# A change to a kernel

A Trainium2 kernel in raw Bass. Each change is traced through the code before it is run; then its result is given, and at the end why.

## The inputs

From the reference program:

~~~python
D_MODEL = 1024
BATCH = 1
SEQ = 256
DEPTH = 1
DEC_BATCH = 8
DEC_SEQ = 1
PAST_LEN = 2048
PAGE_SIZE = 128
D_RNN = D_MODEL
RNN_HEADS = 16
RNN_BLOCK = D_RNN // RNN_HEADS
CONV_W = 4
RG_C = 8.0
SSD_EXPAND = 2
D_INNER = SSD_EXPAND * D_MODEL
SSD_HEAD_DIM = 64
SSD_HEADS = D_INNER // SSD_HEAD_DIM
SSD_GROUPS = 4
HEADS_PER_GROUP = SSD_HEADS // SSD_GROUPS
D_STATE = 128
SSD_CONV_DIM = D_INNER + 2 * SSD_GROUPS * D_STATE
CHUNK = 128
N_EXPERTS = 32
TOP_K = 4
D_EXPERT = D_MODEL
SWIGLU_LIMIT = 7.0
SWIGLU_ALPHA = 1.702
EXPERT_BLOCK = 128
EPS = 1e-6
IN_SPLITS = (D_RNN,
             2 * D_RNN,
             2 * D_RNN + D_INNER,
             2 * D_RNN + D_INNER + SSD_CONV_DIM,
             2 * D_RNN + D_INNER + SSD_CONV_DIM + SSD_HEADS,
             2 * D_RNN + D_INNER + SSD_CONV_DIM + SSD_HEADS + D_MODEL)
N_IN = IN_SPLITS[-1] + D_MODEL
kernel_name = 'hybrid_rglru_ssd_moe_step'
~~~

The reference program's inputs, by name, type and shape:

~~~text
x_prompt: float32 [1, 256, 1024]
x_sample: float32 [8, 1, 1024]
state_lru_conv: float32 [1, 8, 3, 1024]
state_lru_h: float32 [1, 8, 1024]
state_ssd_conv: float32 [1, 8, 3, 3072]
state_ssd: float32 [1, 8, 32, 64, 128]
norm_mix: float32 [1, 1024]
w_in: float32 [1, 1024, 9248]
conv_lru_w: float32 [1, 4, 1024]
conv_lru_b: float32 [1, 1024]
w_rg: float32 [1, 16, 64, 64]
b_rg: float32 [1, 16, 64]
w_ig: float32 [1, 16, 64, 64]
b_ig: float32 [1, 16, 64]
lam: float32 [1, 1024]
w_proj_a: float32 [1, 1024, 1024]
conv_ssd_w: float32 [1, 4, 3072]
conv_ssd_b: float32 [1, 3072]
dt_bias: float32 [1, 32]
a_log: float32 [1, 32]
d_skip: float32 [1, 32]
ssd_norm: float32 [1, 2048]
w_proj_b: float32 [1, 2048, 1024]
w_out: float32 [1, 1024, 1024]
norm_ffn: float32 [1, 1024]
w_router: float32 [1, 1024, 32]
b_router: float32 [1, 32]
w_gate_up: float32 [1, 32, 1024, 2048]
b_gate_up: float32 [1, 32, 2048]
w_down: float32 [1, 32, 1024, 1024]
b_down: float32 [1, 32, 1024]
norm_final: float32 [1024]
~~~

## The kernel

This version passes the check below. Parts that the changes do not touch are left out, as marked.

~~~python
from contextlib import ExitStack
import concourse.bass as bass
from concourse import mybir
from concourse.alu_op_type import AluOpType as ALU
ACT = mybir.ActivationFunctionType
F32 = mybir.dt.float32
U32 = mybir.dt.uint32
I32 = mybir.dt.int32
AXX = mybir.AxisListType.X
P = 128
D = 1024
KT = D // P
TP = 256
TS = 8
NT = TP + TS
CHUNK = 128
CW = 4
HIST = CW - 1
CIN = HIST + TP + CW * TS
S_IN = HIST + TP
HEADS, HD, GROUPS, NS = 32, 64, 4, 128
HPG = HEADS // GROUPS
E, TOPK, SLOTS = 32, 4, 64
MAXP = -(-NT // SLOTS)
EPS = 1e-6
NEG = -1e30
XS, BT, CT, LX = 0, 16, 20, 24
NCONV = 32
GATE, Z, GA, GB, NPLAIN = 0, 8, 24, 32, 40
W_COL = [4096, 5120, 6144, 0, 1024, 2048, 3072, 8224, 7200]
DT_COL = 7168
FILL = (0, 1), (2,), (3, 4), (5,), (6, 7), (8, 9, 10), (11,), (12, 13)
FILLED = sum(map(len, FILL))
SLOT = 2048
NSLOT = 12
BIG = 4 * SLOT
HALF = BIG // 2
PLACES = 4
ROUND = 2
PAIR = 2 * SLOTS
PAIRS = E // 2
UNITS = 6
LAPS = PAIRS * UNITS // PLACES
WARM = 14
def build(nc, a):
    with ExitStack() as ctx:
        def sb(name, shape, dt=F32):
            return ctx.enter_context(nc.sbuf_tensor(name, shape, dt))
        def sem(name):
            return ctx.enter_context(nc.semaphore(name))
        ring = sb("ring", [P, NSLOT * SLOT])
        pc_t = sb("plain_conv", [P, (NPLAIN + NCONV) * NT])
        plain_t, conv_t = pc_t[:, 0:NPLAIN * NT], pc_t[:, NPLAIN * NT:(NPLAIN + NCONV) * NT]
        xT_t = sb("xT", [P, KT * NT])
        exn_t = sb("exn", [P, SLOT + KT * NT])
        ex_t, xnT_t = exn_t[:, 0:SLOT], exn_t[:, SLOT:SLOT + KT * NT]
        ident = sb("ident", [P, P])
        ones = sb("ones", [P, P])
        before = sb("before", [P, P])
# ... lines 60 to 74 left out
        def arena(start, size):
            return ring[:, A0 + start:A0 + start + size]
# ... lines 77 to 118 left out
        def outer_of(i):
            return outer[0 if i < 2 else i % 2]
# ... lines 121 to 137 left out
        def scratch(*shape):
            size = 1
            for n in shape:
                size *= n
            v = plain_t[:, at[0]:at[0] + size]
            at[0] += size
            assert at[0] <= GA * NT
            if len(shape) == 1:
                return v
            names = "abc"[:len(shape)]
            return v.rearrange(f"p ({' '.join(names)}) -> p {' '.join(names)}", **dict(zip(names, shape)))
# ... lines 149 to 169 left out
        ROWS = (P, P, TS)
        LAST = (2, 0, 1)
        ac_dram = nc.dram_tensor("ac_dram", [HEADS, TP], F32, kind="Internal").ap()
        x_dram = nc.dram_tensor("x_dram", [HEADS * HD, TS], F32, kind="Internal").ap()
        y_dram = nc.dram_tensor("y_dram", [HEADS * HD, TS], F32, kind="Internal").ap()
        bc_dram = nc.dram_tensor("bc_dram", [TS, 2 * GROUPS * NS], F32, kind="Internal").ap()
        ps = [ctx.enter_context(nc.psum_tensor(f"bank{i}", [P, 512], F32)) for i in range(8)]
# ... lines 177 to 190 left out
        nth = {name: sum(w == who for _, w in uses[:index[name]]) for name, who in uses}
        def bank(name):
            return ps[2 + index[name] % 6]
        filled, emptied = sem("psum_filled"), {"v": sem("psum_emptied_by_dve"), "s": sem("psum_emptied_by_act")}
        def open_bank(name):
            if index[name] >= 6:
                prev, who = uses[index[name] - 6]
                nc.tensor.wait_ge(emptied[who], nth[prev] + 1)
            return bank(name)
        def take_bank(eng, name):
            eng.wait_ge(filled, index[name] + 1)
            return bank(name)
        names = """a_ready y_half y_half_copied left_scaled out_left ac_stored acc2_emptied acc_emptied acc_ready bc_stored bias_loaded down_bias_loaded cdec_exp
            cdec_ready comb_emptied comb_filled consts_set conv_done conv_step da_exp dec_exp dec_in diag_ready
            dskip_loaded dskip_spread dt_exp dt_z ex_set fin_filled final_loaded fs_stored0 fs_stored1
            g1_ready ga_ready gated_ready gates_exp gates_in gates_loaded gates_set gates_zeroed gu_emptied h_ready
            ha_ready heads_loaded hist_loaded hist_stored hl_stored ht_filled ht_ready ident_set lam_abs lam_exp
            m_ready mark_ready merged_ready out_ready outer_ready passes_ready pg_filled pg_ready pgt_ready
            pick_e_ready pick_ready rms_ready router_loaded sg_ready silu_done smp_ready sqrt_done
            sq0_ready ssq0_set st_done u_ready u_filled u_taken usq_ready part_ready urms_ready rstd_ready ug_ready vec_loaded vec_set w_used wdec_exp wdec_in wr_scaled logits_filled rank0_filled rank0_taken rank12_filled total_filled
            pick0_ready
            x_var x_diag xs_back xs_out xn_ready xt_filled xt_left xt_right xw_ready y_copied y_final y_step y_stored ys_back ys_out
            ysq_ready ysum_ready ypair_ready columns_set rows_set yr_ready yz_ready z_silu""".split()
        S = {name: sem(name) for name in names}
        st_loaded, st_stored = [sem(f"st_loaded{i}") for i in range(4)], [sem(f"st_stored{i}") for i in range(4)]
        place = [(2, 1), (0, 1), (1, 1), (0, 2), (2, 2), (3, 1), (1, 2), (0, 3)]
        m_spread, c_spread = [sem(f"m_spread{i}") for i in range(2)], [sem(f"c_spread{i}") for i in range(2)]
        x_loaded = [sem(f"x_loaded{t}") for t in range(3)]
        bc_landed = [sem(f"bc_landed{i}") for i in range(2)]
        p_comb = [ps[6], ps[7], ps[4], ps[5]]
        p_u = [[ps[2], ps[6]], [ps[3], ps[7]], [ps[4], ps[0]]]
        u_junk = [[u_tok[:, t, 512 * h:512 * h + 512] for h in range(2)] for t in range(3)]
        p_logits, p_rank0, p_rank12, p_total = ps[5], ps[1], ps[2], ps[1]
        p_first, p_xt, p_y, p_ht, p_pg = ps[3:5], ps[0:2], ps[4:6], ps[6], ps[7]
        p_rows = [ps[0:2], ps[2:4], ps[6:8]]
        p_gu = [ps[0:2], ps[2:4]]
        landed = [sem(f"stream_landed{i}") for i in range(4)]
        unit_landed = [sem(f"unit_landed{i}") for i in range(PLACES)]
        half_landed = [sem(f"half_landed{i}") for i in range(PLACES)]
        dve_step, pool_step = sem("dve_step"), sem("pool_step")
        def linker(eng, step):
            count = [0]
            def link(ins):
                count[0] += 1
                ins.then_inc(step, 1)
                eng.wait_ge(step, count[0])
            return link
        def mm(out, w, x, start, stop):
            return nc.tensor.matmul(out, w, x, start=start, stop=stop)
        block = ctx.enter_context(nc.Block())
        @block.sync
        def _(sp):
            sp.dma_start(x_rows[:, 0, :], a["x_prompt"][0, 0:P, :]).then_inc(x_loaded[0], 16)
            sp.dma_start(x_rows[0:TS, 2, :], a["x_sample"][:, 0, :]).then_inc(x_loaded[2], 16)
            for name, r, n in (("lam", 56, 8), ("ssd_norm", 64, 16)):
# ... lines 246 to 276 left out
            def unit_of(j, c):
                if c < 4:
                    return w_gu[2 * j + c // 2, 4 * P * (c % 2):4 * P * (c % 2) + 4 * P, :].rearrange("(p s) n -> p s n", s=4)
                return w_dn[2 * j + c - 4, :, :].rearrange("(p s) n -> p s n", s=8)
            def load_unit(j, c, n):
                sp.dma_start(unit[n % PLACES], unit_of(j, c).rearrange("p s n -> p (s n)")).then_inc(unit_landed[n % PLACES], 16)
            def load_half(j, c, n, h, landed):
                rows = 2 if c < 4 else 4
                sp.dma_start(unit[n % PLACES][:, HALF * h:HALF * h + HALF],
                             unit_of(j, c)[:, rows * h:rows * h + rows, :].rearrange("p s n -> p (s n)")).then_inc(landed, 16)
            def load_columns(j, c, n, h, landed):
                dst = unit[n % PLACES][:, HALF:BIG].rearrange("p (s n) -> p s n", s=4)
                sp.dma_start(dst[:, :, 512 * h:512 * h + 512], unit_of(j, c)[:, 4:8, 512 * h:512 * h + 512]).then_inc(landed, 16)
            for w, k in ((a["w_proj_a"], KT), (a["w_proj_b"], 2 * KT), (a["w_out"], KT)):
                width = SLOT // k
                wv = w[0].rearrange("(k p) c -> p k c", p=P)
                for c in range(D // width):
                    s = c % 4
                    sp.wait_ge(S["acc_ready"], free_at[s])
                    sp.dma_start(stream[s].rearrange("p (k c) -> p k c", k=k),
                                 wv[:, :, c * width:(c + 1) * width]).then_inc(landed[s], 16)
                    tiles += width // P
                    free_at[s] = tiles
                    if k == 2 * KT and c == 4:
                        sp.wait_ge(S["ysum_ready"], GROUPS + 1)
                        sp.wait_ge(S["yz_ready"], GROUPS + 1)
                        sp.wait_ge(filled, index["gb3"] + 1)
                        for n in range(4):
                            sp.wait_ge(st_stored[n], (48, 32, 32, 16)[n])
                        load_unit(0, 0, 0)
                        load_unit(0, 1, 1)
            sp.wait_ge(S["acc_ready"], 88)
            load_unit(0, 2, 2)
            sp.wait_ge(S["acc_ready"], 96)
            load_unit(0, 3, 3)
            def load_pair(p, j, r, first=0, split=(), final=False):
                for c in range(first, UNITS):
                    n = UNITS * r + c
                    used = 2 * UNITS * PAIRS * p + 2 * UNITS * j + 2 * (c - PLACES)
                    if c in split:
                        for h in range(2):
                            sp.wait_ge(S["w_used"], used + 1 + h)
                            load_half(j, c, n, h, (unit_landed, half_landed)[h][n % PLACES])
                        continue
                    sp.wait_ge(S["w_used"], used + 2)
                    if final and c >= 4:
                        load_half(j, c, n, 0, unit_landed[n % PLACES])
                    else:
                        load_unit(j, c, n)
                if final:
                    for h in range(2):
                        for c in (4, 5):
                            load_columns(j, c, UNITS * r + c, h, half_landed[2 - 2 * h + c - 4])
            load_pair(0, 0, 0, first=4, split=(4, 5))
            sp.dma_start(n_final, a["norm_final"].rearrange("(o d) -> o d", o=1).to_broadcast([P, D])).then_inc(S["final_loaded"], 16)
            load_pair(0, 1, 1, split=(0, 1))
            with sp.Fori(1, PAIRS // ROUND - 1) as q:
                for r in range(ROUND):
                    load_pair(0, ROUND * q + r, r)
            for r in range(ROUND):
                load_pair(0, PAIRS - ROUND + r, r, final=r == ROUND - 1)
            sp.wait_ge(S["passes_ready"], 1)
            n_passes = sp.value_load(passes[0:1, 0:1], min_val=1, max_val=MAXP)
# ... lines 340 to 358 left out
        def _(pool):
# ... lines 360 to 375 left out
            def states(name, i):
                return a[name][0, i].rearrange("h (u l) n -> (h u) l n", u=P // HEADS)
            def state_of(i):
                return st[place[i][0]] if i else early_st
            def load_state(i):
                nc.gpsimd.dma_start(state_of(i), states("state_ssd", i)).then_inc(st_loaded[place[i][0]], 16)
            def store_state(i):
                pool.wait_ge(S["st_done"], i + 1)
                nc.gpsimd.dma_start(states("out_9", i), state_of(i)).then_inc(st_stored[place[i][0]], 16)
            def wait_stored(i):
                pool.wait_ge(st_stored[place[i][0]], 16 * place[i][1])
            def outer_product(i):
                nc.gpsimd.tensor_tensor(outer[0], bc[0][:, i, 0].unsqueeze(1).to_broadcast([P, 16, NS]),
                                        x_s[:, :, i].unsqueeze(2).to_broadcast([P, 16, NS]), ALU.mult).then_inc(S["outer_ready"], 1)
# ... lines 390 to 395 left out
            def spread(dst, c, g, landed):
                nc.gpsimd.dma_start(dst, ac_dram[HPG * g:HPG * g + HPG, CHUNK * c:CHUNK * c + CHUNK].unsqueeze(0)
                                    .to_broadcast([P, HPG, CHUNK])).then_inc(landed, 16)
            def load_bc(half):
                for g in range(GROUPS):
                    src = bc_dram[4 * half:4 * half + 4, :].rearrange("b (w g n) -> g b w n", w=2, g=GROUPS)[g]
                    nc.gpsimd.dma_start(bc[half][32 * g:32 * g + 32], src.unsqueeze(0).to_broadcast([32, 4, 2, NS])).then_inc(bc_landed[half], 16)
            def spread_m(i):
                spread(m_dec[i % 2], i // GROUPS, i % GROUPS, m_spread[i % 2])
            def spread_c(g):
                spread(c_dec[g % 2], 1, g, c_spread[g % 2])
# ... lines 407 to 456 left out
        def _(act):
# ... lines 458 to 470 left out
            def take_x(ks):
                for k in ks:
                    b = take_bank(act, f"x{k}")
                    nc.scalar.copy(xT[:, k, :], b[:, 0:NT]).then_inc(emptied["s"], 1)
# ... lines 475 to 477 left out
            take_x(range(2, KT))
            def take_tiles(first, end):
                for t in range(first, end):
                    act.wait_ge(S["acc_ready"], t + 1)
                    if t < NCONV:
                        nc.scalar.copy(cin[:, t, HIST:HIST + TP], ps[t % 2][:, 0:TP])
                        nc.scalar.copy(cin[:, t, S_IN + HIST * TS:CIN], ps[t % 2][:, TP:NT]).then_inc(S["acc_emptied"], 1)
                    elif t < NCONV + NPLAIN:
                        to = t - NCONV if t < 56 else (t - 56 + GB if t < 64 else t - 64 + GA)
                        nc.scalar.copy(plain[:, to, :], ps[t % 2][:, 0:NT]).then_inc(S["acc_emptied"], 1)
                    else:
                        nc.scalar.copy(xnT[:, t - NCONV - NPLAIN, :], ps[t % 2][:, 0:NT]).then_inc(S["acc_emptied"], 1)
# ... lines 490 to 505 left out
            for q in range(8):
                b = take_bank(act, f"ho{q}")
                nc.scalar.copy(hist_out[0:35, 512 * q:512 * q + 512], b[0:35, :]).then_inc(emptied["s"], 1)
            act.wait_ge(emptied["s"], nth["ho7"] + 1)
            act.dma_start(a["out_4"][0, 0], hist_out[0:3, 0:3072]).then_inc(S["hist_stored"], 16)
            act.dma_start(a["out_8"][0, :, 2, :], hist_out[27:35, 0:3072]).then_inc(S["hist_stored"], 16)
# ... lines 512 to 522 left out
            for w in range(2):
                b = take_bank(act, f"bc{w}")
                nc.scalar.copy(bc_rows[0:TS, 512 * w:512 * w + 512], b[0:TS, :]).then_inc(emptied["s"], 1)
            act.wait_ge(emptied["s"], nth["bc1"] + 1)
            act.dma_start(bc_dram[:, :], bc_rows[0:TS, :]).then_inc(S["bc_stored"], 16)
            for t in range(KT):
# ... lines 529 to 531 left out
                nc.scalar.activation(lru[1][:, t, :], b[:, 0:NT], ACT.Sigmoid, bias=b_ig[:, t:t + 1]).then_inc(emptied["s"], 1)
            act.wait_ge(emptied["s"], nth["ig7"] + 1)
            act.wait_ge(S["smp_ready"], 1)
            nc.scalar.activation(da_s, da_s, ACT.Exp).then_inc(S["da_exp"], 1)
# ... lines 536 to 549 left out
            for q in range(2):
                b = take_bank(act, f"hl{q}")
                nc.scalar.copy(h_out_t[0:9, 512 * q:512 * q + 512], b[0:9, :]).then_inc(emptied["s"], 1)
            act.wait_ge(emptied["s"], nth["hl1"] + 1)
            act.dma_start(a["out_3"][0], h_out_t[0:1, :]).then_inc(S["hl_stored"], 16)
            act.dma_start(a["out_7"][0], h_out_t[1:9, :]).then_inc(S["hl_stored"], 16)
            for g in range(GROUPS):
# ... lines 557 to 563 left out
                nc.scalar.copy(fin_st[:, g % 2].rearrange("p t n -> p (t n)"), b[:, :]).then_inc(emptied["s"], 1)
                act.wait_ge(emptied["s"], nth[f"fs{g}"] + 1)
                act.dma_start(a["out_5"][0, 0].rearrange("(g t h) q n -> g (h q) t n", t=4, h=2)[g], fin_st[:, g % 2]).then_inc(S[f"fs_stored{g % 2}"], 16)
            def decay_since_start(g):
                act.wait_ge(c_spread[g % 2], 16 * (g // 2) + 16)
                nc.scalar.activation(c_dec[g % 2], c_dec[g % 2], ACT.Exp).then_inc(S["cdec_exp"], 1)
            def decay_between(i):
                act.wait_ge(S["dec_in"], i + 1)
                nc.scalar.activation(m_dec[i % 2], m_dec[i % 2], ACT.Exp).then_inc(S["dec_exp"], 1)
            def outer_rows(i, l0, n):
                for l in range(l0, l0 + n):
                    ins = nc.scalar.activation(outer_of(i)[:, l, :], bc[i // 4][:, i % 4, 0], ACT.Copy, scale=x_s[:, l, i:i + 1])
                if l0 + n == 16:
                    ins.then_inc(S["outer_ready"], 1)
            def outer_product(i):
                if i > 1:
                    act.wait_ge(S["y_step"], i - 1)
                outer_rows(i, 0, 16)
# ... lines 582 to 615 left out
            def square_gated(tiles, cols, n):
                act.wait_ge(S["yz_ready"], n)
                nc.scalar.activation(plain[:, Z + tiles[0]:Z + tiles[1], cols], yT[:, tiles[0]:tiles[1], cols], ACT.Square).then_inc(S["ysq_ready"], 1)
# ... lines 619 to 641 left out
            def square_u(t, h):
                act.wait_ge(S["u_filled"], 3 * h + t + 1)
                nc.scalar.activation(u_junk[t][h][0:ROWS[t], :], p_u[t][h][0:ROWS[t], :], ACT.Square,
                                     accum_out=ssq_h[0:ROWS[t], t, h:h + 1]).then_inc(S["usq_ready"], 1)
            def root_u(t):
                act.wait_ge(S["part_ready"], t + 1)
                act.wait_ge(S["usq_ready"], 4 + t)
                nc.scalar.activation(ssq[0:ROWS[t], t:t + 1], ssq_h[0:ROWS[t], t, 1:2], ACT.Sqrt, bias=ssq_p[0:ROWS[t], t:t + 1],
                                     scale=1.0 / D).then_inc(S["urms_ready"], 1)
# ... lines 651 to 662 left out
            act.dma_start(y_out[0:E, :], a["b_down"][0]).then_inc(S["down_bias_loaded"], 16)
            def take_right(i, u, bank):
                act.wait_ge(S["xt_filled"], 2 * i + 2)
                for k in range(4, KT):
                    ins = nc.scalar.activation(xt[u][:, k, :], bank[:, P * (k - 4):P * (k - 4) + P], ACT.Copy, scale=n_ffn_x[:, k:k + 1])
                ins.then_inc(S["xt_right"], 1)
            def squash(m):
                act.wait_ge(S["g1_ready"], m + 1)
                nc.scalar.activation(sg, g1, ACT.Sigmoid, scale=1.702).then_inc(S["sg_ready"], 1)
            def take_hidden(m, w):
                act.wait_ge(S["ht_filled"], m + 1)
                nc.scalar.copy(ht[:, w].rearrange("p c s -> p (c s)"), p_ht[:, :]).then_inc(S["ht_ready"], 1)
            act.wait_ge(S["bias_loaded"], 80)
            take_right(0, 0, p_first[1])
# ... lines 677 to 683 left out
            act.wait_ge(S["passes_ready"], 1)
            n_passes = act.value_load(passes[0:1, 0:1], min_val=1, max_val=MAXP)
            def take_pair(p, j, r, final=False, first=False):
                i = PAIRS * p + j
                if first:
                    with act.If(p < 1):
                        act.wait_ge(S["pg_filled"], 1)
                        nc.scalar.copy(pgt[0:E, :], p_pg[0:E, 0:NT]).then_inc(S["pgt_ready"], 1)
                squash(2 * i)
                take_hidden(2 * i, 0)
                act.wait_ge(S["pg_filled"], i + 2)
                nc.scalar.copy(pgt, p_pg[:, 0:NT]).then_inc(S["pgt_ready"], 1)
                squash(2 * i + 1)
                take_hidden(2 * i + 1, 1)
                if not (final and r):
                    for x in range(2):
                        if x:
                            take_right(i + 1, 1 - r, p_xt[1])
                        act.wait_ge(S["w_used"], 2 * UNITS * i + 10 + 2 * x)
                        for h in range(2):
                            ins = nc.scalar.copy(y_out[SLOTS * x:SLOTS * x + SLOTS, 512 * h:512 * h + 512], p_y[x][SLOTS * h:SLOTS * h + SLOTS, :])
                    ins.then_inc(S["y_copied"], 1)
                    return
                nc.scalar.activation(rstd_u[:, 0:1], ones[:, 0:1], ACT.Sqrt)
                act.wait_ge(S["y_half"], p + 1)
                nc.scalar.copy(y_out[:, 0:512], p_y[0][:, :]).then_inc(S["y_half_copied"], 1)
            with act.Fori(0, n_passes) as p:
                with act.If(p > 0):
                    take_right(PAIRS * p, 0, p_first[1])
                take_pair(p, 0, 0, first=True)
                take_pair(p, 1, 1)
                with act.Fori(0, (PAIRS - 4) // 4) as q:
# ... lines 716 to 719 left out
            def square_rows(t, h):
                n = ROWS[t]
                act.wait_ge(S["fin_filled"], 6 * n_passes + (3 + LAST.index(t) if h else t))
                nc.scalar.activation(squares[0:n, t, 512 * h:512 * h + 512], p_rows[t][h][0:n, :],
                                     ACT.Square, accum_out=ssq_h[0:n, t, h:h + 1]).then_inc(S["usq_ready"], 1)
            def root_rows(n_done, t):
                n = ROWS[t]
                act.wait_ge(S["part_ready"], 4 + t)
                act.wait_ge(S["usq_ready"], 10 + n_done)
                nc.scalar.activation(ssq[0:n, t:t + 1], ssq_h[0:n, t, 1:2], ACT.Sqrt, bias=ssq_p[0:n, t:t + 1],
                                     scale=1.0 / D).then_inc(S["urms_ready"], 1)
            def scale_left(n_done, t):
                n = ROWS[t]
                act.wait_ge(S["rstd_ready"], 4 + n_done)
                act.wait_ge(S["left_scaled"], t + 1)
                nc.scalar.activation(rows_out[0:n, t, 0:512], rows_out[0:n, t, 0:512], ACT.Copy,
                                     scale=ssq[0:n, t:t + 1]).then_inc(S["out_left"], 1)
# ... lines 737 to 745 left out
        def _(pe):
            pe.wait_ge(S["ident_set"], 1)
            def turn(out, src, k):
                return nc.tensor.transpose(out, src, ident[0:k, 0:k])
            def keep_clock(n):
                for _ in range(n):
                    mm(ps[1][:, 0:P], ident[:, :], ident[:, :], True, True)
# ... lines 753 to 755 left out
            def turn_x(ks):
                for k in ks:
                    b = open_bank(f"x{k}")
                    for t, n in enumerate(ROWS):
                        ins = turn(b[:, P * t:P * t + n], x_rows[0:n, t, P * k:P * k + P], n)
                    ins.then_inc(filled, 1)
# ... lines 762 to 774 left out
            def in_tile(g, t):
                slot, m = t // 2, t % 2
                if m == 0:
                    pe.wait_ge(landed[slot], 16 * g + 16)
                first = isinstance(g, int) and g == t == 0
                if not first:
# ... lines 781 to 787 left out
            def in_groups(g0, n):
                if n == 1:
                    for t in range(8):
                        in_tile(g0, t)
                else:
                    with pe.Fori(g0, g0 + n) as g:
                        for t in range(8):
                            in_tile(g, t)
# ... lines 796 to 868 left out
            for g in range(GROUPS):
                pe.wait_ge(S["xw_ready"], g + 1)
                pe.wait_ge(emptied["s"], nth["bt1"] + 1)
                b = open_bank(f"s0{g}")
                mm(b[:, :], b_tok[:, 0, g, :], xw[g % 2][:, 0].rearrange("p h q -> p (h q)"), True, True).then_inc(filled, 1)
# ... lines 874 to 896 left out
            for t in range(FILLED, 24):
                in_tile(6 + t // 8, t % 8)
            def project(g0, k_tiles, x_of, tiles0, first=0, end=8, ready=None):
                per = 16 // k_tiles
                for t in range(first, end):
# ... lines 902 to 931 left out
            def add_zeros(start, stop):
                return mm(p_logits[:, 0:3 * E], cmask[0:1, :], cmask[0:1, 0:3 * E], start, stop)
            def logits_step(k):
                pe.wait_ge(S["acc2_emptied"], KT + k + 1)
                for t, n in enumerate(ROWS):
                    mm(p_logits[0:n, E * t:E * t + E], xT[:, k, P * t:P * t + n], w_router[:, k, :], False, False)
                if k == KT - 1:
                    add_zeros(False, True).then_inc(S["logits_filled"], 1)
            def turn_u(t, h, js):
                n = ROWS[t]
                for j in js:
                    ins = turn(p_u[t][h][0:n, P * j:P * j + P], xT[:, 4 * h + j, P * t:P * t + n], P)
                if js[-1] == 3:
                    ins.then_inc(S["u_filled"], 1)
            def keep_busy(bank, n):
                for _ in range(n):
                    mm(bank[:, P:P + MAXP * SLOTS], ident[:, :], slot_no[:, 0:MAXP * SLOTS], True, True)
# ... lines 949 to 980 left out
            mm(p_total[:, 0:E], ones[0:TS, :], mark[0:TS, 2, :], False, True).then_inc(S["total_filled"], 1)
            def gather(bank, ks, ts=range(3)):
                for t in ts:
                    for k in ks:
                        ins = mm(bank[:, P * (k % 4):P * (k % 4) + P], u_tok[0:ROWS[t], t, P * k:P * k + P],
                                 pick[0:ROWS[t], t].rearrange("p w s -> p (w s)"), t == 0 and k % 4 == 0, t == 2 and k % 4 == 3)
                if ts[-1] == 2 and ks[-1] % 4 == 3:
                    ins.then_inc(S["xt_filled"], 1)
            LEFT, RIGHT = range(4), range(4, KT)
# ... lines 990 to 996 left out
            pe.wait_ge(S["u_taken"], 6)
            def turn_hidden(m):
                pe.wait_ge(S["ha_ready"], m + 1)
                cols = u1.rearrange("p (q t) -> p t q", t=4)
                for c in range(4):
                    ins = turn(p_ht[:, P * c:P * c + P], cols[:, c, :], P)
                ins.then_inc(S["ht_filled"], 1)
            def combine(i, c):
                if c == 0 or c >= 4:
                    pe.wait_ge(S["comb_emptied"], KT * i + (c - 1 if c else 2))
                mm(p_comb[c % 4][:, 0:NT], y_out[:, P * c:P * c + P], pgt, True, True).then_inc(S["comb_filled"], 1)
            def turn_rest(t):
                n = ROWS[t]
                for h in range(2):
                    for c in range(4):
                        mm(p_rows[t][h][0:n, P * c:P * c + P], xT[:, 4 * h + c, P * t:P * t + n], ident[:, :], c == 0, False)
            def add_last(t, h):
                n = ROWS[t]
                mm(p_rows[t][h][0:n, :], pgt[:, P * t:P * t + n], y_out[:, 512 * h:512 * h + 512], False, True).then_inc(S["fin_filled"], 1)
            def pair(p, h, r, final=False, first=False):
                j = ROUND * h + r
                i = PAIRS * p + j
                def arrived(c):
                    n = UNITS * r + c
                    pe.wait_ge(unit_landed[n % PLACES], 16 * (LAPS * p + UNITS * ROUND // PLACES * h + n // PLACES + 1))
                    return unit[n % PLACES]
                def half_arrived(slot, nth):
                    pe.wait_ge(half_landed[slot], 16 * (2 * p + nth))
                def second_half(c):
                    if first and c >= 4 or not first and r == 1 and isinstance(h, int) and h == 0 and c < 2:
                        half_arrived((UNITS * r + c) % PLACES, 1)
                def bias(x):
                    for n in range(4):
                        mm(p_gu[x][n // 2][SLOTS * (n % 2):SLOTS * (n % 2) + SLOTS, :].rearrange("s (q t) -> s q t", t=4),
                           pick_e[E * n:E * n + E, x, :], e_bias[E * n:E * n + E, :].rearrange("e (q g t) -> e g q t", g=2, t=4)[:, n % 2], True, False)
                def gate_up(x, k):
                    c, row = 2 * x + k // 4, k % 4
                    w = arrived(c)
                    if row == 2:
                        second_half(c)
                    cols = w[:, 2 * D * row:2 * D * row + 2 * D].rearrange("p (b q g t) -> p b g q t", b=2, g=2, t=4)
                    for n in range(4):
                        ins = mm(p_gu[x][n // 2][SLOTS * (n % 2):SLOTS * (n % 2) + SLOTS, :].rearrange("s (q t) -> s q t", t=4),
                                 xt[r][:, k, SLOTS * x:SLOTS * x + SLOTS], cols[:, n // 2, n % 2], False, k == KT - 1)
                    if k % 2:
                        ins.then_inc(S["w_used"], 1)
                def hidden(x, s):
                    return ht[:, x, s % 4, SLOTS * (s // 4):SLOTS * (s // 4) + SLOTS]
                def down(x, rows):
                    w = arrived(4 + x)
                    for s in rows:
                        if s == 4:
                            second_half(4 + x)
                        for half in range(2):
                            ins = mm(p_y[x][SLOTS * half:SLOTS * half + SLOTS, :], hidden(x, s),
                                     w[:, D * s + 512 * half:D * s + 512 * half + 512], s == 0, s == KT - 1)
                        if s % 4 == 3:
                            ins.then_inc(S["w_used"], 1)
                def down_both(rows, halves, landed_of):
                    w = [landed_of(x) for x in range(2)]
                    for half in halves:
                        for s in rows:
                            for x in range(2):
                                ins = mm(p_y[half][SLOTS * x:SLOTS * x + SLOTS, :], hidden(x, s),
                                         w[x][:, D * s + 512 * half:D * s + 512 * half + 512], s == 0, s == KT - 1)
                    return ins
                def columns_of(half):
                    def landed_of(x):
                        half_arrived(2 - 2 * half + x, 2)
                        return unit[(UNITS * r + 4 + x) % PLACES]
                    return landed_of
                pe.wait_ge(S["pick_e_ready"], i + 1)
                pe.wait_ge(S["xt_left"], i + 1)
                if not first:
                    pe.wait_ge(S["xt_right"], i + 1)
                bias(0)
                for k in range(KT):
                    if first and k == 4:
                        pe.wait_ge(S["xt_right"], i + 1)
                    gate_up(0, k)
                    if first and k == 1:
                        gather(p_first[1], RIGHT)
                    if first and k == 3:
                        with pe.If(p < 1):
                            pe.wait_ge(S["gates_set"], 3)
                            for t, n in enumerate(ROWS):
                                ins = turn(p_pg[0:E, P * t:P * t + n], gates_e[0:n, t, :], n)
                            ins.then_inc(S["pg_filled"], 1)
                    if k == (6 if first else 3):
                        pe.wait_ge(S["y_copied"], i + 1)
                        pe.wait_ge(S["pgt_ready"], i + 1)
                        for c in range(KT):
                            combine(i, c)
                bias(1)
                for k in range(KT):
                    gate_up(1, k)
                    if k == 3:
                        pe.wait_ge(S["comb_emptied"], KT * i + KT + 2)
                        turn_hidden(2 * i)
                        pe.wait_ge(S["pg_ready"], i + 1)
                        for t, n in enumerate(ROWS):
                            ins = turn(p_pg[:, P * t:P * t + n], pg[0:n, t].rearrange("p w s -> p (w s)"), n)
                        ins.then_inc(S["pg_filled"], 1)
                pe.wait_ge(S["gu_emptied"], 2 * i + 1)
                if not (final and r):
                    pe.wait_ge(S["ht_ready"], 2 * i + 1)
                    down(0, range(6))
                    turn_hidden(2 * i + 1)
                    down(0, range(6, KT))
                    pe.wait_ge(S["ht_ready"], 2 * i + 2)
                    down(1, range(4))
                    pe.wait_ge(S["pick_ready"], i + 1)
                    gather(p_xt[0], LEFT)
                    gather(p_xt[1], RIGHT)
                    down(1, range(4, KT))
                    return
                turn_rest(0)
                pe.wait_ge(S["ht_ready"], 2 * i + 1)
                turn_hidden(2 * i + 1)
                pe.wait_ge(S["gu_emptied"], 2 * i + 2)
                turn_rest(1)
                pe.wait_ge(S["ht_ready"], 2 * i + 2)
                pe.wait_ge(S["pgt_ready"], i + 2)
                turn_rest(2)
                down_both(range(4), range(2), lambda x: arrived(4 + x))
                down_both(range(4, KT), [0], columns_of(0)).then_inc(S["y_half"], 1)
                down_both(range(4, KT), [1], columns_of(1)).then_inc(S["w_used"], 4)
                pe.wait_ge(S["y_half_copied"], p + 1)
                for t in range(3):
                    add_last(t, 0)
                pe.wait_ge(S["y_copied"], i + 2)
                for t in (2, 0, 1):
                    add_last(t, 1)
            with pe.Fori(0, n_passes) as p:
                with pe.If(p > 0):
                    pe.wait_ge(S["pick_ready"], PAIRS * p)
                    pe.wait_ge(S["y_copied"], PAIRS * p + 1)
                    gather(p_first[0], LEFT)
                pair(p, 0, 0, first=True)
                pair(p, 0, 1)
                with pe.Fori(0, (PAIRS - 4) // 4) as q:
# ... lines 1138 to 1142 left out
        def _(dve):
            link = linker(dve, dve_step)
            V = nc.vector
            def done(name, ins):
                ins.then_inc(S[name], 1)
# ... lines 1148 to 1170 left out
            V.tensor_copy(rstd[:, 0, :], b[:, 0:NT]).then_inc(emptied["v"], 1)
            dve.wait_ge(emptied["v"], nth["rs0"] + 1)
            for k in range(KT):
                dve.wait_ge(emptied["s"], nth[f"x{k}"] + 1)
                done("xn_ready", V.scalar_tensor_tensor(out=xnT[:, k, :], in0=xT[:, k, :], scalar=n_mix[:, k:k + 1],
                                                        in1=rstd[:, 0, :], op0=ALU.mult, op1=ALU.mult))
# ... lines 1177 to 1183 left out
            def log1p(e, s, s2, p):
                link(V.tensor_scalar(p, e, 2.0, None, ALU.add))
                link(V.reciprocal(p, p))
                link(V.tensor_tensor(s, e, p, ALU.mult))
                link(V.tensor_tensor(s2, s, s, ALU.mult))
                link(V.tensor_scalar(p, s2, 1.0 / 15, None, ALU.mult))
                for n in (13, 11, 9, 7, 5, 3):
                    link(V.scalar_tensor_tensor(out=p, in0=p, scalar=1.0 / n, in1=s2, op0=ALU.add, op1=ALU.mult))
                link(V.scalar_tensor_tensor(out=p, in0=p, scalar=1.0, in1=s, op0=ALU.add, op1=ALU.mult))
# ... lines 1193 to 1208 left out
            def convolve(t):
                dve.wait_ge(S["acc_emptied"], t + 1)
                o = conv[:, t, 0:TP]
                V.tensor_scalar(o, cin[:, t, 0:TP], cvec[:, 0, t:t + 1], cvec[:, 4, t:t + 1], ALU.mult, ALU.add).then_inc(S["conv_step"], 1)
                steps[0] += 1
                for j in range(1, CW):
                    dve.wait_ge(S["conv_step"], steps[0])
                    V.scalar_tensor_tensor(out=o, in0=cin[:, t, j:j + TP], scalar=cvec[:, j, t:t + 1], in1=o,
                                           op0=ALU.mult, op1=ALU.add).then_inc(S["conv_step"], 1)
                    steps[0] += 1
            def convolve_samples(t0, n):
                o = conv[:, t0:t0 + n, TP:NT]
                tmp = tmp_s[:, 0:n * TS].rearrange("p (t b) -> p t b", b=TS)
                def tap(j):
                    return cvec[:, j, t0:t0 + n].unsqueeze(2).to_broadcast([P, n, TS])
                link(V.tensor_tensor(o, cin[:, t0:t0 + n, S_IN:S_IN + TS], tap(0), ALU.mult))
                for j in range(1, CW):
                    link(V.tensor_tensor(tmp, cin[:, t0:t0 + n, S_IN + TS * j:S_IN + TS * j + TS], tap(j), ALU.mult))
                    link(V.tensor_tensor(o, o, tmp, ALU.add))
                return V.tensor_tensor(o, o, tap(CW), ALU.add)
# ... lines 1229 to 1233 left out
            V.tensor_scalar(z, b[0:HEADS, 0:NT], dt_b, None, ALU.add).then_inc(emptied["v"], 1)
            dve.wait_ge(emptied["v"], nth["dt"] + 1)
            link(V.tensor_scalar(mz, z, 0.0, None, ALU.max))
            link(V.tensor_scalar(e, z, -1.0, None, ALU.mult))
# ... lines 1238 to 1252 left out
            V.tensor_copy(last.rearrange("p c h -> p (c h)"), b[:, 128:192]).then_inc(emptied["v"], 1)
            dve.wait_ge(emptied["v"], nth["tok"] + 1)
            V.tensor_tensor(wdec[:, 2, :], last[:, 1, :], tok[:, 3, :], ALU.subtract)
            link(V.tensor_tensor(wdec[:, 0, :], last[:, 0, :], tok[:, 2, :], ALU.subtract))
# ... lines 1257 to 1269 left out
            V.tensor_copy(rstd[:, 0, 0:2 * TS], b[:, 0:2 * TS]).then_inc(emptied["v"], 1)
            dve.wait_ge(emptied["v"], nth["smp"] + 1)
            xs_s = conv[:, XS:XS + 16, TP:NT]
            dve.wait_ge(S["xs_back"], 16)
            done("smp_ready", V.tensor_tensor(x_s, x_s, dt_s.unsqueeze(1).to_broadcast([P, 16, TS]), ALU.mult))
            def step_state(i):
                buf, loads = place[i]
                s_i = st[buf] if i else early_st
                dve.wait_ge(st_loaded[buf], 16 * loads)
                dve.wait_ge(S["outer_ready"], i + 1)
                o_i = outer_of(i)
                done("st_done", V.scalar_tensor_tensor(out=s_i, in0=s_i, scalar=da_s[:, i:i + 1], in1=o_i, op0=ALU.mult, op1=ALU.add))
                dve.wait_ge(S["st_done"], i + 1)
                for l in range(16):
                    ins = V.tensor_tensor_reduce(o_i[:, l, :], s_i[:, l, :], bc[i // 4][:, i % 4, 1], 1.0, 0.0, ALU.mult, ALU.add,
                                                 y_s[:, l, i:i + 1])
                done("y_step", ins)
# ... lines 1287 to 1303 left out
            dve.wait_ge(S["wdec_exp"], 1)
            dve.wait_ge(emptied["v"], nth["xs13"] + 1)
            for g in range(GROUPS):
                hs = slice(HPG * g, HPG * g + HPG)
# ... lines 1308 to 1312 left out
            def ssd(c):
                def differences(g):
                    i = GROUPS * c + g
                    dve.wait_ge(m_spread[i % 2], 16 * (i // 2) + 16)
                    for h in range(HPG):
                        m = m_dec[i % 2][:, h, :]
                        ins = V.scalar_tensor_tensor(out=m, in0=m, scalar=tok[:, 2 + c, HPG * g + h:HPG * g + h + 1],
                                                     in1=cmask[:, :], op0=ALU.subtract, op1=ALU.add)
                    done("dec_in", ins)
                differences(0)
                for g in range(GROUPS):
# ... lines 1324 to 1329 left out
                    if i == 0:
                        dve.wait_ge(emptied["s"], nth["cb1"] + 1)
                    done("m_ready", V.tensor_tensor(m_dec[i % 2], m_dec[i % 2], cb[:, c, g, :].unsqueeze(1).to_broadcast([P, HPG, CHUNK]), ALU.mult))
                    if g + 1 < GROUPS:
# ... lines 1334 to 1350 left out
            def gate_tiles(tiles, cols):
                w = slice(*tiles)
                done("yz_ready", V.tensor_tensor(yT[:, w, cols], yT[:, w, cols], plain[:, Z + tiles[0]:Z + tiles[1], cols], ALU.mult))
            def sum_group(g):
                t = Z + 4 * g
                dve.wait_ge(S["ysq_ready"], g + 1)
                done("ypair_ready", V.tensor_tensor(plain[:, t:t + 2, 0:TP], plain[:, t:t + 2, 0:TP], plain[:, t + 2:t + 4, 0:TP], ALU.add))
                dve.wait_ge(S["ypair_ready"], g + 1)
                done("ysum_ready", V.tensor_tensor(rstd[:, g, 0:TP], plain[:, t, 0:TP], plain[:, t + 1, 0:TP], ALU.add))
# ... lines 1360 to 1370 left out
            dve.wait_ge(S["yz_ready"], GROUPS + 1)
            dve.wait_ge(emptied["s"], nth["gn"] + 1)
            done("yr_ready", V.reciprocal(y_rms, y_rms))
            for g in range(GROUPS):
# ... lines 1375 to 1389 left out
            def pick_tokens(p, j):
                ins = V.tensor_tensor(pick, slot_no[:, bass.ds(SLOTS * p, SLOTS)].unsqueeze(1).unsqueeze(1).to_broadcast([P, 3, 2, SLOTS]),
                                      slot_of[:, :, bass.ds(2 * j, 2)].unsqueeze(3).to_broadcast([P, 3, 2, SLOTS]), ALU.is_equal)
                done("pick_ready", ins)
            def take_left(i, u, bank):
                dve.wait_ge(S["xt_filled"], 2 * i + 1)
                done("xt_left", V.tensor_tensor(xt[u][:, 0:4, :], bank[:, :].rearrange("p (k s) -> p k s", k=4),
                                                n_ffn_x[:, 0:4].unsqueeze(2).to_broadcast([P, 4, PAIR]), ALU.mult))
            def pick_experts(j):
                done("pick_e_ready", V.tensor_copy(pick_e, one_of[:, bass.ds(2 * j, 2)].unsqueeze(2).to_broadcast([P, 2, SLOTS])))
# ... lines 1400 to 1418 left out
            def token_logits(t):
                n = ROWS[t]
                dve.wait_ge(S["urms_ready"], t + 1)
                done("rstd_ready", V.reciprocal(rstd_u[0:n, t:t + 1], ssq[0:n, t:t + 1]))
                dve.wait_ge(S["rstd_ready"], t + 1)
                link(V.scalar_tensor_tensor(out=logits[0:n, t, :], in0=p_logits[0:n, E * t:E * t + E], scalar=rstd_u[0:n, t:t + 1],
                                            in1=b_router[0:n, :], op0=ALU.mult, op1=ALU.add))
                link(V.max(top[0:n, t, :], logits[0:n, t, :]))
                return V.max_index(top_i[0:n, t, :], top[0:n, t, :], logits[0:n, t, :])
            def mark_tokens(t0, n):
                w = slice(t0, t0 + n)
                link(V.tensor_copy(top_f[:, w, :], top_i[:, w, 0:TOPK]))
                link(V.tensor_tensor(hot[:, w], e_no[:, :].unsqueeze(1).unsqueeze(1).to_broadcast([P, n, TOPK, E]),
                                     top_f[:, w, :].unsqueeze(3).to_broadcast([P, n, TOPK, E]), ALU.is_equal))
                done("mark_ready", V.tensor_reduce(mark[:, w, :], hot[:, w].rearrange("p t k e -> p t e k"), AXX, ALU.add))
            def place_tokens(t, rank):
                n = ROWS[t]
                return V.scalar_tensor_tensor(out=slot_of[0:n, t, 0:E], in0=rank, scalar=1.0, in1=mark[0:n, t, :], op0=ALU.add, op1=ALU.mult)
            def pick_first(t):
                done("pick0_ready", V.tensor_tensor(pick[:, t], slot_no[:, 0:SLOTS].unsqueeze(1).to_broadcast([P, 2, SLOTS]),
                                                    slot_of[:, t, 0:2].unsqueeze(2).to_broadcast([P, 2, SLOTS]), ALU.is_equal))
# ... lines 1440 to 1476 left out
            def accumulate(i, c):
                dve.wait_ge(S["comb_filled"], KT * i + c + 1)
                done("comb_emptied", V.tensor_tensor(xT[:, c, :], xT[:, c, :], p_comb[c % 4][:, 0:NT], ALU.add))
            def swiglu(i, x):
                m = 2 * i + x
                dve.wait_ge(S["w_used"], 2 * UNITS * i + 4 * (x + 1))
                V.tensor_scalar(g1, p_gu[x][0][:, :], 7.0, None, ALU.min).then_inc(S["g1_ready"], 1)
                if x:
                    dve.wait_ge(S["ht_filled"], m)
                V.tensor_scalar(u1, p_gu[x][1][:, :], 7.0, -7.0, ALU.min, ALU.max).then_inc(S["gu_emptied"], 1)
                dve.wait_ge(S["gu_emptied"], m + 1)
                V.scalar_tensor_tensor(out=u1, in0=u1, scalar=1.0, in1=g1, op0=ALU.add, op1=ALU.mult).then_inc(S["ug_ready"], 1)
                dve.wait_ge(S["ug_ready"], m + 1)
                dve.wait_ge(S["sg_ready"], m + 1)
                V.tensor_tensor(u1, u1, sg, ALU.mult).then_inc(S["ha_ready"], 1)
            n_passes = dve.value_load(passes[0:1, 0:1], min_val=1, max_val=MAXP)
            with dve.Fori(0, n_passes) as p:
                def work(j, r, final=False):
                    i = PAIRS * p + j
                    dve.wait_ge(S["pg_filled"], i + 1)
# ... lines 1497 to 1519 left out
            def scale_rows(n_done, t):
                n = ROWS[t]
                dve.wait_ge(S["urms_ready"], 4 + n_done)
                done("rstd_ready", V.reciprocal(ssq[0:n, t:t + 1], ssq[0:n, t:t + 1]))
                dve.wait_ge(S["rstd_ready"], 4 + n_done)
                done("out_ready", V.scalar_tensor_tensor(out=rows_out[0:n, t, 512:D], in0=p_rows[t][1][0:n, :], scalar=ssq[0:n, t:t + 1],
                                                         in1=n_final[0:n, 512:D], op0=ALU.mult, op1=ALU.mult))
# ... lines 1527 to 1533 left out
_INS = ['x_prompt', 'x_sample', 'state_lru_conv', 'state_lru_h', 'state_ssd_conv', 'state_ssd', 'norm_mix', 'w_in',
# ... lines 1535 to 1537 left out
_CONV = 3072
_OUTS = [(1, TP, D), (TS, 1, D), (1, 1, HIST, D), (1, 1, D), (1, 1, HIST, _CONV), (1, 1, HEADS, HD, NS),
         (1, TS, HIST, D), (1, TS, D), (1, TS, HIST, _CONV), (1, TS, HEADS, HD, NS)]
def kernel(**inputs):
# ... lines 1542 to 1547 left out
    for name in _INS:
        x = _np.ascontiguousarray(inputs[name])
        arrays[f"in_{name}"] = x
        args[name] = nc.dram_tensor(f"in_{name}", x.shape, _mybir.dt.from_np(x.dtype), kind="ExternalInput").ap()
    for i, shape in enumerate(_OUTS):
        args[f"out_{i}"] = nc.dram_tensor(f"out_{i}", shape, _mybir.dt.float32, kind="ExternalOutput").ap()
# ... lines 1554 to 1557 left out
~~~

## The check

Each version is built for the chip and then run in the instruction-level simulator with its race detector on. The run must end, and the outputs must be finite and agree with the reference within bounds. A version can fail by a data race, a semaphore race, a deadlock, NaN or inf, wrong values, a read of memory that it has not written, or a refusal by the build. The simulator fills memory that was never written with NaN and refuses most reads of bytes that still belong to an earlier tile.

## Change 1, to the kernel above

~~~diff
--- before.py
+++ after.py
@@ -227,6 +227,7 @@
         landed = [sem(f"stream_landed{i}") for i in range(4)]
         unit_landed = [sem(f"unit_landed{i}") for i in range(PLACES)]
         half_landed = [sem(f"half_landed{i}") for i in range(PLACES)]
+        last_half_landed = sem("last_half_landed")
         dve_step, pool_step = sem("dve_step"), sem("pool_step")
         def linker(eng, step):
             count = [0]
@@ -304,6 +305,7 @@
                         for n in range(4):
                             sp.wait_ge(st_stored[n], (48, 32, 32, 16)[n])
                         load_unit(0, 0, 0)
+                    if k == 2 * KT and c == 5:
                         load_unit(0, 1, 1)
             sp.wait_ge(S["acc_ready"], 88)
             load_unit(0, 2, 2)
@@ -313,10 +315,11 @@
                 for c in range(first, UNITS):
                     n = UNITS * r + c
                     used = 2 * UNITS * PAIRS * p + 2 * UNITS * j + 2 * (c - PLACES)
-                    if c in split:
+                    if c in split or final and c == 3:
                         for h in range(2):
                             sp.wait_ge(S["w_used"], used + 1 + h)
-                            load_half(j, c, n, h, (unit_landed, half_landed)[h][n % PLACES])
+                            second = last_half_landed if final else half_landed[n % PLACES]
+                            load_half(j, c, n, h, second if h else unit_landed[n % PLACES])
                         continue
                     sp.wait_ge(S["w_used"], used + 2)
                     if final and c >= 4:
@@ -696,8 +699,10 @@
                 squash(2 * i + 1)
                 take_hidden(2 * i + 1, 1)
                 if not (final and r):
+                    if not first:
+                        take_right(i + 1, 1 - r, p_xt[1])
                     for x in range(2):
-                        if x:
+                        if first and x:
                             take_right(i + 1, 1 - r, p_xt[1])
                         act.wait_ge(S["w_used"], 2 * UNITS * i + 10 + 2 * x)
                         for h in range(2):
@@ -1025,6 +1030,8 @@
                 def second_half(c):
                     if first and c >= 4 or not first and r == 1 and isinstance(h, int) and h == 0 and c < 2:
                         half_arrived((UNITS * r + c) % PLACES, 1)
+                    if final and r and c == 3:
+                        pe.wait_ge(last_half_landed, 16 * p + 16)
                 def bias(x):
                     for n in range(4):
                         mm(p_gu[x][n // 2][SLOTS * (n % 2):SLOTS * (n % 2) + SLOTS, :].rearrange("s (q t) -> s q t", t=4),
@@ -1097,9 +1104,22 @@
                         for t, n in enumerate(ROWS):
                             ins = turn(p_pg[:, P * t:P * t + n], pg[0:n, t].rearrange("p w s -> p (w s)"), n)
                         ins.then_inc(S["pg_filled"], 1)
+                        if final and r:
+                            pe.wait_ge(S["gu_emptied"], 2 * i + 1)
+                            turn_rest(0)
                 pe.wait_ge(S["gu_emptied"], 2 * i + 1)
                 if not (final and r):
+                    if not first:
+                        pe.wait_ge(S["pick_ready"], i + 1)
+                        gather(p_xt[0], LEFT)
+                        gather(p_xt[1], RIGHT)
                     pe.wait_ge(S["ht_ready"], 2 * i + 1)
+                    if not first:
+                        turn_hidden(2 * i + 1)
+                        down(0, range(KT))
+                        pe.wait_ge(S["ht_ready"], 2 * i + 2)
+                        down(1, range(KT))
+                        return
                     down(0, range(6))
                     turn_hidden(2 * i + 1)
                     down(0, range(6, KT))
@@ -1110,11 +1130,10 @@
                     gather(p_xt[1], RIGHT)
                     down(1, range(4, KT))
                     return
-                turn_rest(0)
+                pe.wait_ge(S["gu_emptied"], 2 * i + 2)
+                turn_rest(1)
                 pe.wait_ge(S["ht_ready"], 2 * i + 1)
                 turn_hidden(2 * i + 1)
-                pe.wait_ge(S["gu_emptied"], 2 * i + 2)
-                turn_rest(1)
                 pe.wait_ge(S["ht_ready"], 2 * i + 2)
                 pe.wait_ge(S["pgt_ready"], i + 2)
                 turn_rest(2)
~~~

### Trace

1. Hunks in order.
 - New semaphore `last_half_landed`.
 - SP: `load_unit(0, 1, 1)` moves from `c == 4` to `c == 5` of the `w_proj_b` stream.
 - SP `load_pair`: in the final pair, unit c=3 loads as two halves, on `unit_landed[1]` and `last_half_landed`.
 - ACT `take_pair`: when not first, `take_right(i + 1, 1 - r, p_xt[1])` (bank 1) precedes both `p_y` copies.
 - PE `second_half`: a wait on `last_half_landed` for c=3 of the final pair.
 - PE at `k == 3` of the second `gate_up`: the final pair waits `gu_emptied` and runs `turn_rest(0)` (banks 0, 1).
 - PE, pairs neither first nor final: both gathers go ahead of `turn_hidden(2 * i + 1)`, then unbroken `down(0)` and `down(1)`.
 - PE, final tail: `turn_rest(1)` (banks 2, 3) precedes `turn_hidden(2 * i + 1)`.

2. The semaphore. The name list holds 115, and the printed arrays and singles add 34, so about 150 after the change. The Trainium skill's overview gives 256 per NeuronCore. It is defined in `build` before the engine blocks, so SP and PE both see it.

3. Moved `load_unit(0, 1, 1)`. For `k == 16`, `width = 128` and c runs 0..7, so `c == 5` occurs once. The waits on `ysum_ready`, `yz_ready`, `filled` and `st_stored` run on the same queue one trip earlier. The place was already free to receive data at c=4, so nothing after that could legally use it. `unit_landed[1]` still gets one 16 for this unit, and before issuing it SP waits on nothing fed by it. The load only arrives later.

4. Final c=3, addresses. With r=1, n = 6+3 = 9, so the place is 1. `rows = 2` for c<4, and each half is 2 × 2048 = 4096 columns = `HALF`. The halves cover [0:4096) and [4096:8192). The PE reads `2 * D * row`, so rows 0 and 1 lie in the first half and rows 2 and 3 in the second; `if row == 2: second_half(c)` sits at the right row.

5. Final c=3, is the old occupant finished? At j=15, used = 192p + 180 − 2 = 192p + 178. The unit index is 93, and its predecessor in place 1 is index 89, i.e. j=14, c=5. That unit is read by `down(1, ...)` of pair 14. Its `s == 3` increment is the 179th of the pass and `s == 7` the 180th. Half 0 waits 179, after s=0..3, whose columns end at 4096. Half 1 waits 180. Under the new order pair 14 runs `down(0, range(KT))` then `down(1, range(KT))`, giving 177, 178, 179, 180. The TensorE page states that matmuls complete in program order, so those counts mean the reads are over.

6. Final c=3, counts on landing. `arrived(3)` waits 16·(24p + 3·7 + 9//4 + 1) = 16·(24p+24). Indices 1, 5, ..., 93 are 24 loads per pass on `unit_landed[1]`, so half 0 makes the 24th. `last_half_landed` gets one 16 per final pair and the wait is `16 * p + 16`. Passes after the first are loaded in omitted SP lines; `half_arrived`'s `2 * p + nth` already depends on those repeating the split and final forms. `half_landed` gets nothing from c=3, so `columns_of` still finds its second 16. Only one DMA can be in flight on the new semaphore: the next pass's load needs `w_used` from work the PE does after this wait.

7. Can SP block itself? Its order is c=0,1,2, halves at 179 and 180, then c=4 at used+2 = 182. Count 182 comes when pair 15 finishes `gate_up(0, 3)`, which needs only unit 90, loaded earlier. PE reaches row 6 of x=1 with both c=3 halves already issued. No cycle.

8. PE early gathers, middle pair, i=5 in pass 0. `gu_emptied` ≥ 11 means `swiglu(5, 0)` has read `p_gu[0]` = banks 0, 1. The gathers write `p_xt` = banks 0, 1. The `g1` read precedes the `u1` read that increments, and the PSUM page gives VectorE a strict FIFO, so both reads are covered. Open accumulation in banks 2, 3 ended with `gate_up(1, 7)`. Bank 1's earlier ACT reader was covered by this pair's `xt_right` wait at the top.

9. Is waiting for `pick_ready` ≥ i+1 before `turn_hidden(2i+1)` a deadlock? The position of `pick_tokens` inside `work` is left out. The printed needs of `swiglu(i, 1)` are `w_used` 12i+8, `ht_filled` 2i+1 and `sg_ready` 2i+2. All follow from PE work ahead of the wait: `gate_up(1, 7)`, `turn_hidden(2i)`, and the `pg_filled` i+2 increment that lets ACT reach `squash(2 * i + 1)`. So wherever `pick_tokens` stands relative to the second swiglu, the printed waits are met. It must precede `take_left(i+1)`, which consumes its gather. No printed wait in it depends on `down`.

10. ACT order. After `take_hidden(2i+1, 1)`, which needs `ht_filled` 2i+2, it waits `xt_filled` 2i+4. PE issues the gathers, then `ht_ready` 2i+1 (already produced by ACT), then `turn_hidden(2i+1)`. PE's next ACT need is `ht_ready` 2i+2, issued before `take_right`. Then `w_used` 12i+10 and 12i+12 follow from the downs. No loop of waits appears.

11. Overwrites from that move. `xt[1 - r]` was last read by pair i−1, whose matmuls precede the gather in PE order. ACT reads bank 1 and then bank 4 while PE writes bank 5, all different banks. Bank 1 is next written by `bias(0)` of pair i+1, behind `xt_right` i+2; bank 0 is behind `xt_left`. `y_copied` is still attached to the last x=1 copy. The first pair keeps its old order on both engines: PE gathers after `down(1, range(4))`, ACT uses `if first and x`. Pair 14 counts as not final-and-r on both sides.

12. `down` in the new branch. `ht[:, 0]` is covered by `ht_ready` 2i+1 and `ht[:, 1]` by 2i+2. `p_y` = banks 4, 5 were combine banks; `comb_emptied` ≥ 8i+10 was waited at k=3. Bank 6 is rewritten by `turn_hidden(2i+1)` only after `ht_ready` 2i+1.

13. Final pair, `turn_rest(0)` at k=3. It reads all of `xT`; `comb_emptied` ≥ 8i+8+2 just before it covers all eight accumulates, the offset 2 matching `combine`'s own c−1 at c=4 (8i+3). The `gu_emptied` 2i+1 wait is already implied by `turn_hidden(2i)`, whose `ha_ready` follows it on DVE. Banks 0, 1 differ from the running group in banks 2, 3, so a `first_mm` there clears no bit of that group.

14. Final tail. `gu_emptied` 2i+2 now precedes `turn_hidden(2i+1)`. `swiglu(i, 1)` needs `ht_filled` 2i+1 only before that increment, which exists. `turn_rest(1)` fills banks 2, 3 after DVE has read them. `ht_ready` 2i+1 still guards bank 6. `turn_rest(2)` (banks 6, 7) keeps its `ht_ready` 2i+2 and `pgt_ready` i+2 waits.

15. Weighing. No printed line breaks. The riskiest new access is the early gather into banks 0, 1; `pe.wait_ge(S["gu_emptied"], 2 * i + 1)` with `pe.wait_ge(S["pick_ready"], i + 1)` closes it. The residual doubt is the unseen order in `work` and the omitted later-pass loads. The forecast is a pass.

Verdict before the run: it passes the check (chance of passing: 87 in 100).

### Result

The version passed the check. It also gave the right result on a Trainium2 chip.

## Why change 1 passed

A near version failed with a semaphore race:

~~~text
SemaphoreRace: PE (I-4980) waits for semaphore $244 half_landed1 >= 32, which can be met by SP (I-344) (incremented it to 32) and also by SP (I-352) (incremented it to 48): on hardware the wait may pass after either.
~~~

From that version to this one:

~~~diff
--- before.py
+++ after.py
@@ -42,5 +42,4 @@
 UNITS = 6
 LAPS = PAIRS * UNITS // PLACES
-HALVES = 2, 3, 2, 2
 WARM = 14
 def build(nc, a):
@@ -229,4 +228,5 @@
         unit_landed = [sem(f"unit_landed{i}") for i in range(PLACES)]
         half_landed = [sem(f"half_landed{i}") for i in range(PLACES)]
+        last_half_landed = sem("last_half_landed")
         dve_step, pool_step = sem("dve_step"), sem("pool_step")
         def linker(eng, step):
@@ -319,5 +319,6 @@
                         for h in range(2):
                             sp.wait_ge(S["w_used"], used + 1 + h)
-                            load_half(j, c, n, h, (unit_landed, half_landed)[h][n % PLACES])
+                            second = last_half_landed if final else half_landed[n % PLACES]
+                            load_half(j, c, n, h, second if h else unit_landed[n % PLACES])
                         continue
                     sp.wait_ge(S["w_used"], used + 2)
@@ -1026,10 +1027,10 @@
                     return unit[n % PLACES]
                 def half_arrived(slot, nth):
-                    pe.wait_ge(half_landed[slot], 16 * (HALVES[slot] * p + nth))
+                    pe.wait_ge(half_landed[slot], 16 * (2 * p + nth))
                 def second_half(c):
                     if first and c >= 4 or not first and r == 1 and isinstance(h, int) and h == 0 and c < 2:
                         half_arrived((UNITS * r + c) % PLACES, 1)
                     if final and r and c == 3:
-                        half_arrived(1, 2)
+                        pe.wait_ge(last_half_landed, 16 * p + 16)
                 def bias(x):
                     for n in range(4):
@@ -1069,5 +1070,5 @@
                 def columns_of(half):
                     def landed_of(x):
-                        half_arrived(2 - 2 * half + x, HALVES[2 - 2 * half + x])
+                        half_arrived(2 - 2 * half + x, 2)
                         return unit[(UNITS * r + 4 + x) % PLACES]
                     return landed_of
~~~

The near version broke at the completion count for unit c=3 of the final pair, now split in halves. In the near version its second half went to `half_landed[1]`. That semaphore held 16 from the early split, the c=3 half raised it to 32, and `load_columns` for c=5, h=1 raised it to 48.

SP issues those columns once `w_used` reaches 184 in pass 0, which `gate_up(0, 7)` supplies. PE waits for 32 only later, at k=6 of `gate_up(1, k)`. Nothing makes the columns wait for that PE step or for the c=3 half to land, so both DMAs can be in flight, and the message says the wait can be met by I-344 or I-352.

The deciding rule is the message's, and the Trainium skill's DMA page agrees: a DMA's engines finish independently, so two DMAs in flight on one semaphore can fill a count before either has fully landed.

Here `second = last_half_landed if final else half_landed[n % PLACES]` gives the half its own semaphore, and `pe.wait_ge(last_half_landed, 16 * p + 16)` can be met only by it. The next pass's c=3 half needs `w_used` counts that PE makes after this wait. `half_landed[1]` is back to two increments per pass, as `16 * (2 * p + nth)` expects.

The trace in hindsight. The forecast was right. Step 6 decided it: one increment of 16 per final pair on the new semaphore, with no second load in flight on it, which is exactly what the near version lacked.

Step 7 is false where it says "row 6 of x=1": the wait sits at k=6, where row is 2. The order it concludes from this still holds. Step 13 is false where it says `turn_rest(0)` "reads all of `xT`": it reads only columns 0 to 127 of each of the eight tiles, and the wait on all eight accumulates covers those.

Step 15 ranked the early gather as riskiest, while the near version broke at the half's semaphore. Step 9 rested on the left-out body of `work` and step 6 on left-out later-pass loads. The simulator pass and the reported chip run settle step 9 for the inputs run; the number of passes is not shown, so they settle step 6's later-pass loads only if those inputs needed a second pass.

To carry over. When a load is split and its half is given an existing DMA semaphore, check whether another DMA on that semaphore, one that the wait does not count, is ordered neither after the consumer's wait nor after the increments that the wait counts; if so, the count does not identify the half.
